# Start-up of the first layer: order of the input tiles, split of the first modulated chunk between ScalarE and VectorE, and the matching waits on TensorE

A Trainium2 kernel in raw Bass, reviewed for correctness before it was run.

## The reference

~~~python
import jax, jax.numpy as jnp
from jax import lax
import numpy as np
D_MODEL = 1024
BATCH = 1
SEQ = 512
DEPTH = 2
GRID_W = 64
CTX_LEN = 256
HEAD_DIM = 64
GROUP_W = D_MODEL // 4
A_HEADS = GROUP_W // HEAD_DIM
A_KV = A_HEADS // 2
B_HEADS = GROUP_W // HEAD_DIM
B_KV = B_HEADS // 2
F_CH = 64
F_GROUPS = GROUP_W // F_CH
R_HEADS = GROUP_W // HEAD_DIM
MIX_W = 4 * GROUP_W
Q_BLOCK = 128
WINDOW = 128
RET_CHUNK = 128
ROPE_THETA = 10000.0
FF_DIM = -(-8 * D_MODEL // (3 * 256)) * 256
ALPHA = (2.0 * DEPTH) ** 0.25
BETA = (8.0 * DEPTH) ** -0.25
NORM_EPS = 1e-6
NEG_INF = -1e30
F32 = jnp.float32
SPLITS = (A_HEADS * HEAD_DIM, A_KV * HEAD_DIM, A_KV * HEAD_DIM,
          B_HEADS * HEAD_DIM, B_KV * HEAD_DIM, B_KV * HEAD_DIM,
          F_GROUPS * F_CH,
          GROUP_W, GROUP_W, GROUP_W, GROUP_W)
SPLIT_IDX = tuple(int(i) for i in np.cumsum(SPLITS)[:-1])
IN_W = sum(SPLITS)
kernel_name = 'hybrid_parallel_group_dit_block'
def layer_norm(x, w=None, b=None):
    xf = x.astype(F32)
    mu = jnp.mean(xf, -1, keepdims=True)
    var = jnp.mean(jnp.square(xf - mu), -1, keepdims=True)
    y = (xf - mu) * lax.rsqrt(var + NORM_EPS)
    if w is not None:
        y = y * w.astype(F32) + b.astype(F32)
    return y.astype(x.dtype)
def rms_norm(x, w):
    xf = x.astype(F32)
    y = xf * lax.rsqrt(jnp.mean(jnp.square(xf), -1, keepdims=True) + NORM_EPS) * w.astype(F32)
    return y.astype(x.dtype)
def modulate(x, shift, scale):
    return layer_norm(x) * (1.0 + scale) + shift
def post_norm(x, y, w, b):
    return layer_norm(ALPHA * x + y, w, b)
def heads(t):
    return t.reshape(t.shape[:-1] + (t.shape[-1] // HEAD_DIM, HEAD_DIM))
def group_q(q, n_kv):
    return q.reshape(q.shape[:2] + (n_kv, q.shape[2] // n_kv, q.shape[3]))
def rope_tables(pos, n_freq):
    inv = ROPE_THETA ** (-jnp.arange(n_freq, dtype=F32) / n_freq)
    ang = pos[:, None] * inv[None, :]
    return jnp.cos(ang), jnp.sin(ang)
def rotate(x, cos, sin):
    f = cos.shape[-1]
    c = cos[None, :, None, :].astype(x.dtype)
    s = sin[None, :, None, :].astype(x.dtype)
    x1, x2 = x[..., :f], x[..., f:]
    return jnp.concatenate([x1 * c - x2 * s, x2 * c + x1 * s], -1)
def rope_2d(x, tab):
    cos_r, sin_r, cos_c, sin_c = tab
    h = x.shape[-1] // 2
    return jnp.concatenate([rotate(x[..., :h], cos_r, sin_r), rotate(x[..., h:], cos_c, sin_c)], -1)
def gqa_attend(q, k, v, sink):
    s = jnp.einsum('bqkgd,bskd->bkgqs', q, k).astype(F32) * (q.shape[-1] ** -0.5)
    if sink is not None:
        snk = jnp.broadcast_to(sink.astype(F32)[None, :, :, None, None], s.shape[:-1] + (1,))
        p = jax.nn.softmax(jnp.concatenate([s, snk], -1), axis=-1)[..., :-1]
    else:
        p = jax.nn.softmax(s, axis=-1)
    o = jnp.einsum('bkgqs,bskd->bqkgd', p.astype(v.dtype), v)
    return o.reshape(o.shape[:2] + (-1,))
def global_attention(q, k, v):
    B, S, KV, G, d = q.shape
    nb = S // Q_BLOCK
    qb = jnp.moveaxis(q.reshape(B, nb, Q_BLOCK, KV, G, d), 1, 0)
    o = lax.map(lambda blk: gqa_attend(blk, k, v, None), qb)
    return jnp.moveaxis(o, 0, 1).reshape(B, S, -1)
def window_attention(q, k, v, k_c, v_c, sink):
    B, S, KV, G, d = q.shape
    nb = S // Q_BLOCK
    w3 = 3 * Q_BLOCK
    lc = k_c.shape[1]
    qb = q.reshape(B, nb, Q_BLOCK, KV, G, d)
    def band(t):
        tp = jnp.pad(t, ((0, 0), (Q_BLOCK, Q_BLOCK), (0, 0), (0, 0))).reshape(B, nb + 2, Q_BLOCK, KV, d)
        return jnp.concatenate([tp[:, :-2], tp[:, 1:-1], tp[:, 2:]], axis=2)
    kw, vw = band(k), band(v)
    scale = d ** -0.5
    s_loc = jnp.einsum('bnqkgd,bnskd->bnkgqs', qb, kw).astype(F32) * scale
    blk = jnp.arange(nb, dtype=jnp.int32)[:, None]
    qpos = blk * Q_BLOCK + jnp.arange(Q_BLOCK, dtype=jnp.int32)[None, :]
    kpos = (blk - 1) * Q_BLOCK + jnp.arange(w3, dtype=jnp.int32)[None, :]
    kp = kpos[:, None, :]
    valid = (jnp.abs(kp - qpos[:, :, None]) <= WINDOW) & (kp >= 0) & (kp < S)
    s_loc = jnp.where(valid[None, :, None, None], s_loc, NEG_INF)
    s_ctx = jnp.einsum('bnqkgd,bskd->bnkgqs', qb, k_c).astype(F32) * scale
    s_snk = jnp.broadcast_to(sink.astype(F32)[None, None, :, :, None, None], s_loc.shape[:-1] + (1,))
    p = jax.nn.softmax(jnp.concatenate([s_loc, s_ctx, s_snk], -1), axis=-1)
    p_loc = p[..., :w3].astype(v.dtype)
    p_ctx = p[..., w3:w3 + lc].astype(v.dtype)
    o = (jnp.einsum('bnkgqs,bnskd->bnqkgd', p_loc, vw)
         + jnp.einsum('bnkgqs,bskd->bnqkgd', p_ctx, v_c))
    return o.reshape(B, S, -1)
def fourier_mix(u, f_mix):
    B, L, _ = u.shape
    ug = u.astype(F32).reshape(B, L, F_GROUPS, F_CH)
    z = jnp.fft.fft2(ug, axes=(1, 3), norm='ortho').real.astype(u.dtype)
    return jnp.einsum('blgc,gce->blge', z, f_mix).reshape(B, L, -1)
def retention_scan(q, k, v, log_g, state0):
    Bn, L, H, _ = q.shape
    n = L // RET_CHUNK
    def chunks(t):
        return t.reshape(Bn, n, RET_CHUNK, H, t.shape[-1]).transpose(1, 0, 3, 2, 4)
    idx = jnp.arange(RET_CHUNK, dtype=F32)
    diff = idx[:, None] - idx[None, :]
    decay_in = jnp.where(diff >= 0, jnp.exp(log_g[:, None, None] * jnp.maximum(diff, 0.0)), 0.0)
    xi = jnp.exp(log_g[:, None] * (idx + 1.0))[None, :, :, None]
    zeta = jnp.exp(log_g[:, None] * (RET_CHUNK - 1.0 - idx))[None, :, :, None]
    g_chunk = jnp.exp(log_g * RET_CHUNK)[None, :, None, None]
    def step(state, blk):
        qi, ki, vi = blk
        inner = jnp.einsum('bhqd,bhsd->bhqs', qi, ki) * decay_in
        o = jnp.einsum('bhqs,bhsv->bhqv', inner, vi) + jnp.einsum('bhqd,bhdv->bhqv', qi, state) * xi
        state = state * g_chunk + jnp.einsum('bhsd,bhsv->bhdv', ki * zeta, vi)
        return state, o
    state, o = lax.scan(step, state0, (chunks(q), chunks(k), chunks(v)))
    return o.transpose(1, 0, 3, 2, 4).reshape(Bn, L, H, v.shape[-1]), state
def retention_state(k, v, log_g):
    L = k.shape[1]
    w = jnp.exp(log_g[:, None] * (L - 1.0 - jnp.arange(L, dtype=F32))[None, :])
    return jnp.einsum('blhd,blhv,hl->bhdv', k, v, w)
def bidir_retention(ql, kl, vl, qc, kc, vc, log_g, need_ctx):
    Bn, _, H, dk = ql.shape
    zeros = jnp.zeros((Bn, H, dk, vl.shape[-1]), F32)
    o_l = 0.0
    o_c = 0.0
    for direction in range(2):
        f = (lambda t: t[:, ::-1]) if direction == 1 else (lambda t: t)
        lg = log_g[direction]
        if need_ctx:
            oc, s_ctx = retention_scan(f(qc), f(kc), f(vc), lg, zeros)
            o_c = o_c + f(oc)
        else:
            s_ctx = retention_state(f(kc), f(vc), lg)
        ol, _ = retention_scan(f(ql), f(kl), f(vl), lg, s_ctx)
        o_l = o_l + f(ol)
    return o_l, (o_c if need_ctx else None)
def retention_out(o, g, gn_w):
    mu = jnp.mean(o, -1, keepdims=True)
    var = jnp.mean(jnp.square(o - mu), -1, keepdims=True)
    on = ((o - mu) * lax.rsqrt(var + NORM_EPS)).reshape(o.shape[:2] + (-1,)) * gn_w.astype(F32)
    return (jax.nn.silu(g.astype(F32)) * on).astype(g.dtype)
def swiglu(h, w_gu, w_dn):
    g, u = jnp.split(h @ w_gu, 2, axis=-1)
    return (jax.nn.silu(g) * u) @ w_dn
def mixer(hl, hc, w_in, a_qn, a_kn, b_sink, f_mix, r_decay, r_gn, w_out, grid_tab, seq_tab, need_ctx):
    pl = jnp.split(hl @ w_in, SPLIT_IDX, axis=-1)
    pc = jnp.split(hc @ w_in, SPLIT_IDX, axis=-1)
    qa = rope_2d(rms_norm(heads(pl[0]), a_qn), grid_tab)
    ka = rope_2d(rms_norm(heads(pl[1]), a_kn), grid_tab)
    ka_c = rms_norm(heads(pc[1]), a_kn)
    va, va_c = heads(pl[2]), heads(pc[2])
    a_l = global_attention(group_q(qa, A_KV), jnp.concatenate([ka, ka_c], 1), jnp.concatenate([va, va_c], 1))
    sink = b_sink.reshape(B_KV, B_HEADS // B_KV)
    qb = rope_2d(heads(pl[3]), grid_tab)
    kb = rope_2d(heads(pl[4]), grid_tab)
    kb_c, vb, vb_c = heads(pc[4]), heads(pl[5]), heads(pc[5])
    b_l = window_attention(group_q(qb, B_KV), kb, vb, kb_c, vb_c, sink)
    f_l = fourier_mix(pl[6], f_mix)
    log_g = jax.nn.log_sigmoid(r_decay.astype(F32))
    cos_t, sin_t = seq_tab
    kscale = HEAD_DIM ** -0.5
    qr = rotate(heads(pl[7]), cos_t, sin_t).astype(F32)
    kr = rotate(heads(pl[8]), cos_t, sin_t).astype(F32) * kscale
    o_l, o_c = bidir_retention(qr, kr, heads(pl[9]).astype(F32),
                               heads(pc[7]).astype(F32), heads(pc[8]).astype(F32) * kscale,
                               heads(pc[9]).astype(F32), log_g, need_ctx)
    r_l = retention_out(o_l, pl[10], r_gn)
    y_l = jnp.concatenate([a_l, b_l, f_l, r_l], -1) @ w_out
    if not need_ctx:
        return y_l, None
    a_c = gqa_attend(group_q(rms_norm(heads(pc[0]), a_qn), A_KV), ka_c, va_c, None)
    b_c = gqa_attend(group_q(heads(pc[3]), B_KV), kb_c, vb_c, sink)
    f_c = fourier_mix(pc[6], f_mix)
    r_c = retention_out(o_c, pc[10], r_gn)
    y_c = jnp.concatenate([a_c, b_c, f_c, r_c], -1) @ w_out
    return y_l, y_c
def setup_inputs(seed: int = 0) -> dict:
    key = jax.random.key(seed)
    ks = jax.random.split(key, 20)
    D = D_MODEL
    def nrm(k, shape, s):
        return jax.random.normal(k, shape, F32) * s
    gamma0 = 1.0 - 2.0 ** (-5.0 - jnp.arange(R_HEADS, dtype=F32))
    decay_logit = jnp.log(gamma0 / (1.0 - gamma0))
    return {
        'x': nrm(ks[0], (BATCH, SEQ, D), 1.0),
        'c': nrm(ks[1], (BATCH, D), 1.0),
        'ctx': nrm(ks[2], (BATCH, CTX_LEN, D), 1.0),
        'c_ctx': nrm(ks[3], (D,), 1.0),
        'w_mod': nrm(ks[4], (DEPTH, D, 6 * D), 0.5 * D ** -0.5),
        'b_mod': nrm(ks[5], (DEPTH, 6 * D), 0.02),
        'w_in': nrm(ks[6], (DEPTH, D, IN_W), D ** -0.5),
        'a_q_norm': 1.0 + nrm(ks[7], (DEPTH, HEAD_DIM), 0.02),
        'a_k_norm': 1.0 + nrm(ks[8], (DEPTH, HEAD_DIM), 0.02),
        'b_sink': nrm(ks[9], (DEPTH, B_HEADS), 0.5),
        'f_mix': nrm(ks[10], (DEPTH, F_GROUPS, F_CH, F_CH), F_CH ** -0.5),
        'r_decay': decay_logit[None, None, :] + nrm(ks[11], (DEPTH, 2, R_HEADS), 0.05),
        'r_gn_w': 1.0 + nrm(ks[12], (DEPTH, GROUP_W), 0.02),
        'w_out': nrm(ks[13], (DEPTH, MIX_W, D), BETA * MIX_W ** -0.5),
        'ln1_w': 1.0 + nrm(ks[14], (DEPTH, D), 0.02),
        'ln1_b': nrm(ks[15], (DEPTH, D), 0.02),
        'w_gate_up': nrm(ks[16], (DEPTH, D, 2 * FF_DIM), D ** -0.5),
        'w_down': nrm(ks[17], (DEPTH, FF_DIM, D), BETA * FF_DIM ** -0.5),
        'ln2_w': 1.0 + nrm(ks[18], (DEPTH, D), 0.02),
        'ln2_b': nrm(ks[19], (DEPTH, D), 0.02),
    }
def reference(x, c, ctx, c_ctx, w_mod, b_mod, w_in, a_q_norm, a_k_norm, b_sink, f_mix, r_decay,
              r_gn_w, w_out, ln1_w, ln1_b, w_gate_up, w_down, ln2_w, ln2_b):
    S = x.shape[1]
    rows = S // GRID_W
    t = jnp.arange(rows * GRID_W, dtype=jnp.int32)
    row = (t // GRID_W).astype(F32)
    col = (t % GRID_W).astype(F32)
    axis_freq = HEAD_DIM // 4
    grid_tab = rope_tables(row, axis_freq) + rope_tables(col, axis_freq)
    seq_tab = rope_tables(t.astype(F32), HEAD_DIM // 2)
    for layer in range(DEPTH):
        need_ctx = layer < DEPTH - 1
        mod_l = jax.nn.silu(c) @ w_mod[layer] + b_mod[layer]
        sh1, sc1, g1, sh2, sc2, g2 = [m[:, None, :] for m in jnp.split(mod_l, 6, axis=-1)]
        mod_c = jax.nn.silu(c_ctx) @ w_mod[layer] + b_mod[layer]
        csh1, csc1, cg1, csh2, csc2, cg2 = jnp.split(mod_c, 6, axis=-1)
        y_l, y_c = mixer(modulate(x, sh1, sc1), modulate(ctx, csh1, csc1), w_in[layer],
                         a_q_norm[layer], a_k_norm[layer], b_sink[layer], f_mix[layer], r_decay[layer],
                         r_gn_w[layer], w_out[layer], grid_tab, seq_tab, need_ctx)
        x = post_norm(x, g1 * y_l, ln1_w[layer], ln1_b[layer])
        x = post_norm(x, g2 * swiglu(modulate(x, sh2, sc2), w_gate_up[layer], w_down[layer]),
                      ln2_w[layer], ln2_b[layer])
        if need_ctx:
            ctx = post_norm(ctx, cg1 * y_c, ln1_w[layer], ln1_b[layer])
            ctx = post_norm(ctx, cg2 * swiglu(modulate(ctx, csh2, csc2), w_gate_up[layer], w_down[layer]),
                            ln2_w[layer], ln2_b[layer])
    return x
_drawn_inputs = setup_inputs
def setup_inputs(seed=0):
    import zlib
    import numpy as np
    out = dict(_drawn_inputs(seed))
    spreads = {}
    factors = {'ctx': 3.921,
     'c_ctx': 2.954,
     'b_mod': 5.306,
     'a_q_norm': 33.922,
     'a_k_norm': 29.09,
     'b_sink': 25.64,
     'r_gn_w': 51.831}
    for name, (base, spread) in spreads.items():
        noise = np.random.default_rng([zlib.crc32(name.encode()), seed]).standard_normal(out[name].shape)
        drawn = base * np.exp(spread * noise) if base else spread * noise
        out[name] = __import__('jax').numpy.asarray(drawn.astype(out[name].dtype))
    for name, factor in factors.items():
        out[name] = (out[name] * factor).astype(out[name].dtype)
    return out
~~~

## The kernel before

This version passed the check below.

Parts that the change does not touch are left out, as marked.

~~~python
from contextlib import ExitStack
import numpy as np
import concourse.bass as bass
from concourse import mybir
ALU = mybir.AluOpType
ACT = mybir.ActivationFunctionType
F32 = mybir.dt.float32
R32 = mybir.dt.float32r
AX = mybir.AxisListType.X
P = 128
D = 1024
DEPTH = 2
CTX, SEQ = 256, 512
TOK = CTX + SEQ
NT = TOK // P
CT = CTX // P
HD = 64
FF = 2816
FC = FF // P
HALF = FC // 2
KC = D // P
GRID_W = 64
ALPHA = (2.0 * DEPTH) ** 0.25
EPS = 1e-6
NEG = -1e30
RING = 8
LAT = list(range(CT, NT))
ALL = list(range(NT))
LATENT_FIRST = LAT + ALL[0:CT]
SEGMENTS = {"win": [4] * 9, "modB": [0] * 8, "modG": [0] * 4, "wout": [4] * 4,
            "gu0": [4] * HALF, "dn0": [4, 4, 3, 3, 4, 4], "gu1": [4] * HALF, "dn1": [4, 4, 3, 4, 4, 3]}
KEPT = (3, 8)
NORM_SPOT = {(0, 1): (4, 7, 7), (0, 2): (3, 6, 6)}
MOD_BLOCKS = {"modA": [0, 1, 2, 3], "modB": [6, 7, 8, 9], "modG": [4, 5], "modC": [10, 11]}
START_TILES = [2, 3, 0, 4, 1, 5]
FIRST_FAST = {(DEPTH - 1, 0): 3, (DEPTH - 1, 1): 0}
STEPS = 7
FAST_FIRST = 4
BY_DVE = (3, 4)
ACT_UNITS = [((DEPTH - 1, "dn1"), 0), ((DEPTH - 1, "dn1"), 1)]
LOADED_WITH = (0, 1, 1, 2, 3, 4, 5)
def is_fast(l, fh, f):
    return f >= FIRST_FAST.get((l, fh), HALF)
def fast_number(l, fh, f):
    return sum(is_fast(l, h, j) for h in range(2) for j in range(HALF) if (h, j) < (fh, f))
def fast_chunks():
    return [(l, h, f) for l in range(DEPTH) for h in range(2) for f in range(HALF) if is_fast(l, h, f)]
def gu_units(l, fh, f):
    return sum(2 if is_fast(l, fh, j) else 1 for j in range(f))
def segment(key):
    if key == (1, "win"):
        return [-4] * 2 + [4] * 7
    if key[1][:2] == "gu":
        fast = [is_fast(key[0], int(key[1][2]), f) for f in range(HALF)]
        return sum(([FAST_FIRST, STEPS - FAST_FIRST] if one else [4] for one in fast), [])
    return SEGMENTS[key[1]]
def fast_part(key, i):
    if key[1][:2] != "gu":
        return None
# ... lines 60 to 85 left out
POOL_ALL, ACT_HIGH, DVE_LOW = range(3)
# ... lines 87 to 96 left out
FFN_MODS = {(0, 0): [(1, "modA", 0), (0, "modC", 0), (1, "modA", 1), (0, "modC", 1)],
# ... lines 98 to 114 left out
FFN_WHEN = ffn_plan()
# ... lines 116 to 147 left out
def build(nc, x, c, ctx_in, c_ctx, w_mod, b_mod, w_in, a_q_norm, a_k_norm, b_sink, f_mix, r_decay,
          r_gn_w, w_out, ln1_w, ln1_b, w_gate_up, w_down, ln2_w, ln2_b, out):
    tab = {k: nc.inline_tensor(v, name="tab_" + k)[tuple(slice(None) for _ in v.shape)] for k, v in tables().items()}
    sums_dram = nc.dram_tensor("weight_sums", (len(fast_chunks()), P, 4, 512), F32, kind="Internal").ap()
    stack = ExitStack()
    with stack:
# ... lines 154 to 161 left out
        X_AT = at[0]
        X = place("resid", [P, NT, D])
        act_hi = place("act_hi", [P, KC, TOK], R32)
        HI_END = at[0]
        act_lo = place("act_lo", [P, KC, TOK], R32)
        LO_END = at[0]
# ... lines 168 to 170 left out
        RING_AT = at[0]
        ring_hi = place("ring_hi", [P, RING, 512], R32)
        ring_lo = place("ring_lo", [P, RING, 512], R32)
        PR = at[0]
        at[0] += 62720
        BR = at[0]
# ... lines 177 to 273 left out
        ps = stack.enter_context(nc.psum_tensor("ps", [P, 8, 512], F32))
        sems = {}
        def sem(*name):
            key = "_".join(str(n) for n in name)
            if key not in sems:
                sems[key] = stack.enter_context(nc.semaphore(key))
# ... lines 280 to 294 left out
        N_CONST = 3
# ... lines 296 to 326 left out
        COL_NO = {item: n for n, item in enumerate([(0, "modA", i) for i in range(4)] + [(0, "modB", i) for i in range(4)]
# ... lines 328 to 336 left out
        GATE_NO = {(l, seg, i): 4 * l + 2 * s + i for l in range(DEPTH) for s, seg in enumerate(("modG", "modC")) for i in range(2)}
        GATE_OUT = {}
# ... lines 339 to 353 left out
        TAIL = LAT[-1]
# ... lines 355 to 470 left out
        SCANS = ((0, 1, 2, 3, 4), (1, 0, 5, 4, 3))
        def state_sums(t):
            return ps[:, 1 + t // 2, (t % 2) * 256:(t % 2) * 256 + 256].rearrange("p (c d e) -> p c d e", c=2, d=2)
        IDLE = ({}, {1: 8, 3: 10})
        MIX_LOADS = ((4, 5, 6, 7, 8), (2, 1, 1, 2, 3))
# ... lines 476 to 479 left out
        T_ORDER = ((1, 0), (1, 1), (3, 0), (3, 1), (2, None), (6, None))
        T_DONE = {1: 2, 3: 4, 2: 5, 6: 6}
# ... lines 482 to 490 left out
        FILL = [(0, "modB", i) for i in range(4)] + [(0, "modG", i) for i in range(2)]
# ... lines 492 to 500 left out
        BIAS_ROWS = [(0, "modC"), (1, "modG"), (1, "modC")]
# ... lines 502 to 512 left out
        MID = (DEPTH - 1, 1)
        IN_HALVES = {MID: (1, 3), (0, 1): (3,)}
# ... lines 515 to 522 left out
        NORMS = [(l, w) for l in range(DEPTH) for w in (1, 2)]
# ... lines 524 to 559 left out
        def _(sp):
# ... lines 561 to 704 left out
            for n, t in enumerate(LAT):
                for h in range(2 if t == TAIL else 1):
                    sp.wait_ge(sem("x_ready"), n + h + 1)
                    part = slice(h * 512, (h + 1) * 512) if t == TAIL else slice(0, D)
                    sp.dma_start(out[0, (t - CT) * P:(t - CT + 1) * P, part], X[:, t, part]).then_inc(sem("out_sent"), 16)
            sp.wait_ge(sem("out_sent"), 16 * (len(LAT) + 1))
        @block.gpsimd
# ... lines 712 to 820 left out
        def _(pe):
# ... lines 822 to 825 left out
            def joined(o, a_hi, a_lo, b_hi, b_lo, first, last):
                nc.tensor.matmul(o, a_hi, b_hi, start=first, stop=False, skip_group_check=True)
                nc.tensor.matmul(o, a_hi, b_lo, start=False, stop=False, skip_group_check=True)
                return nc.tensor.matmul(o, a_lo, b_hi, start=False, stop=last, skip_group_check=True)
            def keep_clock(bank, n):
                for _ in range(n):
                    nc.tensor.matmul(ps[:, bank, 0:P], ident_r[:, :], ident_r[:, :], start=True, stop=True, skip_group_check=True)
# ... lines 833 to 907 left out
            def key_transpose(l, t):
                if t < CT:
                    need(pe, "pre_ready", l, pre_count(l, 3, t))
                else:
                    need(pe, "post_ready", l, pre_count(l, 3, t - CT))
                for k in range(2):
                    mm = nc.tensor.transpose(ps[:, 7, 256 + k * P:256 + (k + 1) * P], k_tok[:, NT - 1 - t, k * P:(k + 1) * P],
                                             ident[:, :])
                mm.then_inc(sem("qk_T"), 1)
            def project(l):
                g = SLOT0[(l, "win")]
                key = (l - 1, 2)
                tp = [0]
                def tpose(b, n, t):
                    nc_ = {0: 3, 1: 3, 2: 4}[b]
                    need(pe, "post_ready", l, pre_count(l, b, n))
                    if tp[0] >= 2:
                        need(pe, "qk_read", l, tp[0] - 1)
                    for k in range(2 if kv_only(l, b, t) else 0, nc_):
                        mm = nc.tensor.transpose(ps[:, 6 + tp[0] % 2, k * P:(k + 1) * P], post[:, tp[0] % 2, k * P:(k + 1) * P], ident[:, :])
                    mm.then_inc(sem("qk_T"), 1)
                    tp[0] += 1
                if l > 0:
                    for n, t in enumerate(block_tiles(l, 0)):
                        wait_low(pe, key, n)
                        for j in range(8):
                            pe.wait_ge(own_ready, j + 1)
                            s, w = slice(t * P, (t + 1) * P), slice(256 if kv_only(l, 0, t) else 0, 512)
                            mm = product(ps[:, t, w], act_hi[:, j, s], act_lo[:, j, s], own_hi[j][:, w], own_lo[j][:, w],
                                         j == 0, j == KC - 1)
                            if j == KC - 1:
                                mm.then_inc(sem("own_used") if n == NT - 1 else sem("win_acc"), 1)
                            if n < 3 and j == 7:
                                transposes(key, 3 + n)
                    g += 8
                if l == 0:
                    keep_clock(2, 26)
                def bank_free(b, t):
                    parts = len(token_parts(l))
                    c, r = divmod(t, 2)
                    if b == 3 and t < 4 and r < parts:
                        need(pe, "gate_silu", l, 2 * r + c + 1)
                    else:
                        pb = min(b, 3) - 1 if t in block_tiles(l, min(b, 3) - 1) else min(b, 3) - 2
                        need(pe, "pre_ready", l, pre_count(l, pb, block_tiles(l, pb).index(t)))
                def slices(b, js, some):
                    tiles = block_tiles(l, b)
                    for j in js:
                        slot = win_last_slot(l, b) - 7 + j
                        slot_wait(pe, slot)
                        numbered = list(enumerate(tiles))
                        if b == 3 and j == 0:
                            numbered.sort(key=lambda x: x[1] < 4)
                        for n, t in numbered:
                            if n not in some:
                                continue
                            if b == 0:
                                pe.wait_ge(sem("start_lo"), j + 2 if j else 1 if t >= CT else 2)
                            elif j == 0:
                                bank_free(b, t)
                            s, w = slice(t * P, (t + 1) * P), slice(256 if kv_only(l, b, t) else 0, 512)
                            mm = product(ps[:, t, w], act_hi[:, j, s], act_lo[:, j, s],
                                         ring_hi[:, slot % RING, w], ring_lo[:, slot % RING, w], j == 0, j == KC - 1)
                            if n == (CT - 1 if b == 0 and j == 0 else numbered[-1][0]):
                                mm.then_inc(ring_used, 1)
                            elif j == KC - 1:
                                mm.then_inc(sem("win_acc"), 1)
                for b in range(1 if l else 0, 3):
                    nt = len(block_tiles(l, b))
                    for j in range(8):
                        if b == 0 and j in (0, 2, 4):
                            n = j // 2 + 1
                            slices(b, [j], LAT[:2] if j == 0 else range(3))
                            start_rows(n, 7 - n % 2)
                            slices(b, [j], LAT[2:] if j == 0 else range(3, nt))
                            if j == 0:
                                slices(b, [j], range(CT))
                            start_columns(n, 7 - n % 2)
                        elif l > 0 and b == 1 and j == 7:
                            slices(b, [j], range(2))
                            tpose(0, 3, block_tiles(l, 0)[3])
                            slices(b, [j], range(2, nt))
# ... lines 990 to 999 left out
                for j in range(4):
                    slot_wait(pe, g)
                    for q in range(2):
                        k = 2 * j + q
                        for c in range(2):
                            w = slice(q * 256 + c * P, q * 256 + (c + 1) * P)
                            for r, (c0, width) in enumerate(token_parts(l)):
# ... lines 1007 to 1009 left out
                                mm = product(ps[:, 2 * c + r, 0:width], ring_hi[:, g % RING, w], ring_lo[:, g % RING, w],
                                             act_hi[:, k, s], act_lo[:, k, s], k == 0, k == KC - 1)
                        if q:
                            mm.then_inc(ring_used, 1)
# ... lines 1014 to 1041 left out
            def attention(l):
# ... lines 1043 to 1047 left out
                def scores(i):
# ... lines 1049 to 1067 left out
                    for c0, k0, m in runs:
                        edge = g == "B" and t >= CT
                        here = [(c0 + (kk - k0) * P, 0 if kk < t else 1) for kk in range(k0, k0 + m) if edge and kk >= CT and kk != t]
                        for a in range(2):
                            last[a] = nc.tensor.matmul(flat[a][:, c0:c0 + m * P], qk[rows[a], b, t * P:(t + 1) * P],
# ... lines 1073 to 1365 left out
            def gate_up(l, fh):
# ... lines 1367 to 1370 left out
                def chunk(g, f):
# ... lines 1372 to 1379 left out
                    for j in range(4):
                        slot_wait(pe, g + j)
                        for q in range(2):
                            k = 2 * j + q
                            for gu in range(2):
                                w = slice(q * 256 + gu * P, q * 256 + (gu + 1) * P)
                                wh, wl = ring_hi[:, (g + j) % RING, w], ring_lo[:, (g + j) % RING, w]
                                for r in range(parts):
# ... lines 1388 to 1391 left out
                                    s = slice(lo_col + r * width, lo_col + (r + 1) * width)
                                    mm = product(o, wh, wl, act_hi[:, k, s], act_lo[:, k, s], k == 0, k == 7)
                        mm.then_inc(ring_used, 1)
                def fast_chunk(g, f):
# ... lines 1396 to 1414 left out
                def part(f, r, last):
                    early = l == DEPTH - 1 and (f, r) == (0, 0)
                    for gu, j in [(gu, j) for h in ((0, 2) if early else (0,)) for gu in range(2)
# ... lines 1418 to 1423 left out
                        for k in (2 * j, 2 * j + 1):
                            w = slice(k % 2 * 256 + gu * P, k % 2 * 256 + (gu + 1) * P)
                            wh, wl = (ring_hi[:, g % RING, w], ring_lo[:, g % RING, w]) if f else (own_hi[j][:, w], own_lo[j][:, w])
                            mm = product(o, wh, wl, act_hi[:, k, s], act_lo[:, k, s], k == 0, k == 7)
                        if last and gu:
                            mm.then_inc(ring_used, 1)
                        if l == DEPTH - 1 and r == 0 and (f, gu, j) in ((0, 1, 2), (1, 1, 0)):
                            transposes((l, 1), 2 + f)
                if fh == 0:
                    key, nt = (l, 1), len(tiles_of(l))
                    n_parts = nt // 2
                    if key == MID:
                        keep_clock(0, 31)
                    rest = list(range(2 if key == MID else 3, nt))
                    steps = [(f, r) for r in range(n_parts) for f in range(2)]
# ... lines 1439 to 1492 left out
                                if n == 0:
                                    arrived(p, j)
                                mm = piece(p, j, t)
                                if n == nt - 1:
                                    mm.then_inc(ring_used, 1)
                    for j in range(max(by_tile, 1), 3 if p == 3 else HALF):
                        if p == 0 and j == 2:
                            mod_gates(l, "modC", 6)
                        arrived(p, j)
                        for n, t in enumerate(tiles):
                            mm = piece(p, j, t)
                            if n == nt - 1:
                                mm.then_inc(ring_used, 1)
                            elif j == HALF - 1:
                                mm.then_inc(sem("dn_acc"), 1)
                    if p == 3:
                        last_pass(l, (l, 2), tiles, "dn", 3, dn_slot(l, 3, 3), 11,
                                  lambda j, s: tuple(h[:, s] for h in hid_slot(3, 3 + j)),
                                  lambda j: need(pe, "hid_split", l, splits_to(3, 3 + j)))
            pe.wait_ge(sem("start_set"), 1)
            pe.wait_ge(sem("c_row_ready"), 1)
            nc.tensor.transpose(ps[:, 2, 0:2 * KC], c_row[:, :], ident[0:2 * KC, 0:2 * KC]).then_inc(sem("c_T"), 1)
            pe.wait_ge(sem("b_in"), 16)
            nc.tensor.transpose(ps[:, 3, 0:DEPTH * 48], b_rows[:, :], ident[0:DEPTH * 48, 0:DEPTH * 48]).then_inc(sem("b_T"), 1)
            for n in range(4):
                start_transposes(n)
            pe.wait_ge(c_ready, 1)
            start_rows(0, 0)
            for n in range(4, NT):
                start_transposes(n)
            start_columns(0, 0)
            for l in range(DEPTH):
                tiles = tiles_of(l)
                project(l)
                attention(l)
                fourier(l)
                retention(l)
                mix_out(l)
                gate_up(l, 0)
                down(l, 0)
                gate_up(l, 1)
                down(l, 1)
        @block.scalar
        def _(act):
            a = nc.scalar
            def mod_gates(l, seg, bank):
                for i, b in enumerate(MOD_BLOCKS[seg]):
                    n = GATE_OUT[(l, seg, i)]
                    for o in range(streams_of((l, seg, i))):
                        act.wait_ge(gate_out, n + o + 1)
                        a.activation(bc[:, o, (b % 2) * 512:(b % 2 + 1) * 512], ps[:, bank + (n + o) % 2, :],
                                     ACT.Copy).then_inc(gate_read, 1)
            def norm_steps(key, tiles):
                last = key == (DEPTH - 1, 2)
                nt = len(tiles)
# ... lines 1548 to 1550 left out
                def sd1(n):
                    t = tiles[n]
                    need(act, "var1", key, n + 1)
                    sd = 20 if last and t == TAIL else 14
                    a.activation(st[:, t, sd:sd + 1], st[:, t, sd - 1:sd], ACT.Sqrt, bias=eps[:, :]).then_inc(sem("sd1"), 1)
                def sd2(n):
                    t = tiles[n]
                    need(act, "sum2", key, n + 1)
                    if n >= 2:
                        need(act, "xn_T", key, n - 1)
                    a.activation(xn[:, n % 2, :], X[:, t, :], ACT.Square, bias=st[:, t, 17:18], scale=-float(D),
                                 accum_out=st[:, t, 30:31]).then_inc(sem("square2"), 1)
                    need(act, "square2", key, n + 1)
                    a.activation(st[:, t, 31:32], st[:, t, 30:31], ACT.Sqrt, bias=eps[:, :],
                                 scale=1.0 / D ** 3).then_inc(sem("sd2"), 1)
                def normalize(n):
                    t = tiles[n]
                    need(act, "scale2", key, n + 1)
                    if n >= 2:
                        need(act, "xn_T", key, n - 1)
                    a.activation(xn[:, n % 2, :], X[:, t, :], ACT.Identity, bias=st[:, t, 33:34],
                                 scale=st[:, t, 32:33]).then_inc(sem("xn_ready"), 1)
                def modulate_blocks(n, blocks):
                    stream = 0 if tiles[n] >= CT else 1
                    for k in blocks:
                        ins = a.activation(h_rows(key, n)[:, k * P:(k + 1) * P], ps[:, 6 + k // 4, (k % 4) * P:(k % 4 + 1) * P],
                                           ACT.Identity, bias=mod_col[:, 2 * which, k, stream:stream + 1],
                                           scale=mod_col[:, 2 * which + 1, k, stream:stream + 1])
                    return ins
                def modulate(n):
# ... lines 1581 to 1584 left out
                def high(n, k0=0, k1=KC):
                    cols = slice(tiles[n] * P, (tiles[n] + 1) * P)
                    a.activation(act_hi[:, k0:k1, cols], h_rows(key, n)[:, k0 * P:k1 * P].rearrange("p (k t) -> p k t", k=k1 - k0),
                                 ACT.Copy).then_inc(sem("h_hi"), 1)
                def h_done(n):
# ... lines 1590 to 1666 left out
            def project(l):
# ... lines 1668 to 1692 left out
                for b in range(3):
                    if b == 1:
                        for n, t in enumerate(block_tiles(l, 0)):
                            need(act, "ssq_ready", l, n + 1)
                            h0 = 4 if kv_only(l, 0, t) else 0
                            a.activation(rms[:, t, h0:], ssq[:, t, h0:], ACT.Sqrt, bias=eps[:, :], scale=1.0 / HD).then_inc(sem("rms_sd"), 1)
                    if b == 2:
                        for n in range(NT - held_back(l, 0), NT):
# ... lines 1701 to 1763 left out
            def attention(l):
# ... lines 1765 to 1786 left out
                def out_hi(i):
                    g, t, b, _ = pairs[i]
                    a.activation(act_hi[:, 2 * "AB".index(g) + b, t * P:(t + 1) * P], ps[:, 7, 0:P], ACT.Copy).then_inc(sem("o_hi"), 1)
                def loads(s):
                    if s == 4:
# ... lines 1792 to 1804 left out
                    if s == 6:
# ... lines 1806 to 1809 left out
                        a.activation(chunk_decay[:, :], lg_half[:, l, :, :].rearrange("p d c -> p (d c)"), ACT.Exp,
                                     scale=float(P)).then_inc(sem("zeta_ready"), 1)
                for s in range(1, total + 3):
                    loads(s)
# ... lines 1814 to 1846 left out
            def ab_copy(l, n):
# ... lines 1848 to 1850 left out
                for half, bank in enumerate(ab_banks(l, 2 * n)):
                    a.activation(four_ab[:, t:t + 2, :].rearrange("p t (c a n) -> p a (t c) n", c=4, a=2)[:, half, :, :],
                                 ps[:, bank, :].rearrange("p (c n) -> p c n", c=8), ACT.Copy,
                                 scale=1.0 if t >= CT else (SEQ / CTX) ** 0.5).then_inc(sem("ab_ready"), 1)
            def fourier(l):
                need_ctx = l < DEPTH - 1
# ... lines 1857 to 1862 left out
                if need_ctx:
                    need(act, "four_done", l, 2)
                    a.activation(four_eo[:, :, 0:CTX], ps[:, 5, :].rearrange("p (c n) -> p c n", c=2), ACT.Copy).then_inc(sem("four_copied"), 1)
                for ch in range(2):
                    need(act, "four_done", l, ch + (3 if need_ctx else 1))
                    a.activation(four_eo[:, ch, CTX:TOK], ps[:, 6 + ch, :], ACT.Copy).then_inc(sem("four_copied"), 1)
                need(act, "four_ready", l, 1)
                live = slice(0 if need_ctx else CTX, TOK)
                for ch in range(2):
                    a.activation(act_hi[:, 4 + ch, live], four_y[:, ch, live], ACT.Copy).then_inc(sem("four_hi"), 1)
            def group_norm(l):
                items = ret_items(l)
# ... lines 1875 to 1893 left out
                def out_hi(c):
                    need(act, "y_ready", l, c + 1)
                    a.activation(act_hi[:, 6 + c, live], gn_x[c][:, live], ACT.Copy).then_inc(sem("y_hi"), 1)
                out_copy(0)
                squares(0)
# ... lines 1899 to 1914 left out
            def hid_high(l, p, q):
                cols = slice(0 if l < DEPTH - 1 else CTX, TOK)
                j = hid_chunk(p, q)
                need(act, "hid_ready", l, p // 2 * HALF + j + 1)
# ... lines 1919 to 1946 left out
            def gate_half(l, fh):
                width, parts = (384, 2) if l < DEPTH - 1 else (512, 1)
                lo_col = 0 if l < DEPTH - 1 else CTX
                g0 = SLOT0[(l, f"gu{fh}")]
                def chunk(f, done, free):
# ... lines 1952 to 1999 left out
                            mod_gates(l, "modC", 6)
                        hid_high(l, p, j)
                        if (l, p, j) == (DEPTH - 1, 2, 6):
                            down_highs(1)
                if fh == 0 and is_fast(l, 1, 0):
                    fast_highs(l, 1, 0)
            for n, t in enumerate(LAT):
                act.dma_start(X[:, t, :], x[0, n * P:(n + 1) * P, :]).then_inc(tile_in[t], 16)
            act.wait_ge(c_in, 32)
            a.activation(c_row[:, :], c_row[:, :], ACT.Silu).then_inc(sem("c_row_ready"), 1)
            act.wait_ge(sem("eps_set"), 1)
            a.activation(silu_warm[:, :], eps[:, :], ACT.Sqrt)
            act.wait_ge(sem("c_T"), 1)
            act.wait_ge(sem("start_set"), 1)
            a.activation(c_pairs[:, 0:2 * KC].rearrange("p (k s) -> p k s", s=2), ps[:, 2, 0:2 * KC].rearrange("p (s k) -> p k s", s=2),
                         ACT.Copy)
            a.activation(c_silu[:, :, :], ps[:, 2, 0:2 * KC].rearrange("p (s k) -> p s k", s=2), ACT.Copy).then_inc(c_ready, 1)
            def start_row_read(n, bank):
                act.wait_ge(sem("start_mod_used"), 2 * n + 2)
                if n >= 2:
                    act.wait_ge(col_out, n - 1)
                a.activation(mod_rows[:, n % 2, :], ps[:, bank, :], ACT.Copy).then_inc(sem("start_rows_ready"), 1)
            def modulate(k):
                cols, s0 = slice(CTX, TOK), slice(0, CTX)
                a.activation(xnT[:, k, cols], xnT[:, k, cols], ACT.Identity, bias=mod_col[:, 0, k, 0:1],
                             scale=mod_col[:, 1, k, 0:1]).then_inc(sem("start_h"), 1)
                if k == 0:
                    act.wait_ge(sem("start_h"), 1)
                    a.activation(act_hi[:, k, cols], xnT[:, k, cols], ACT.Copy).then_inc(sem("start_hi"), 1)
                a.activation(xnT[:, k, s0], xnT[:, k, s0], ACT.Identity, bias=mod_col[:, 0, k, 1:2],
                             scale=mod_col[:, 1, k, 1:2]).then_inc(sem("start_h"), 1)
                act.wait_ge(sem("start_h"), 2 * k + 2)
                rest = slice(0, CTX if k == 0 else TOK)
                a.activation(act_hi[:, k, rest], xnT[:, k, rest], ACT.Copy).then_inc(sem("start_hi"), 1)
            for step in range(NT + 2):
                if step < NT:
                    t = START_TILES[step]
                    act.wait_ge(sem("start_var"), step + 1)
                    a.activation(st[:, t, 31:32], st[:, t, 30:31], ACT.Sqrt, bias=eps[:, :]).then_inc(sem("start_sd"), 1)
                if step == NT:
                    start_row_read(0, 0)
                n = step - 2
                if n >= 0:
                    t = START_TILES[n]
                    act.wait_ge(sem("start_T"), n + 1)
                    for q in range(2):
                        ins = a.activation(xnT[:, 4 * q:4 * q + 4, t * P:(t + 1) * P],
                                           ps[:, 4 + 2 * (n % 2) + q, :].rearrange("p (k t) -> p k t", t=P), ACT.Copy)
                    ins.then_inc(sem("start_raw"), 1)
            act.wait_ge(sem("start_raw"), NT)
            for k in range(KC):
                if k % 2 == 0:
                    act.wait_ge(col_read, k // 2 + 1)
                modulate(k)
                if k in (1, 3, 5):
                    start_row_read(k // 2 + 1, 7 - (k // 2 + 1) % 2)
            load_layer(0)
            act.wait_ge(sem("lg_in"), 16)
            a.activation(lg_raw[:, :, :, :], lg_raw[:, :, :, :], ACT.Exp, scale=-1.0).then_inc(sem("lg_exp"), 1)
            act.wait_ge(sem("lg_exp"), 1)
            a.activation(lg_raw[:, :, :, :], lg_raw[:, :, :, :], ACT.Ln, bias=1.0).then_inc(sem("lg_ln"), 1)
            for l in range(DEPTH):
                tiles = tiles_of(l)
                nt = len(tiles)
# ... lines 2064 to 2086 left out
        def _(dve):
# ... lines 2088 to 2094 left out
            def done(ins, name):
                raised[name] = raised.get(name, 0) + 1
                ins.then_inc(sem(name), 1)
                dve.wait_ge(sem(name), raised[name])
            def low(dst, src, high):
                return v.tensor_tensor(dst, src, high.bitcast(F32), ALU.subtract)
            def residual(l, seg, p, n, t, nt, last_slot, half, fresh):
# ... lines 2102 to 2105 left out
                cols = slice(half * 512, half * 512 + 512)
                link(v.tensor_tensor(y, y, bc[:, 0 if t >= CT else 1, cols], ALU.mult))
                if fresh:
                    ins = v.scalar_tensor_tensor(X[:, t, cols], X[:, t, cols], ALPHA, y, ALU.mult, ALU.add)
# ... lines 2110 to 2125 left out
            def norm_steps(key, tiles, first):
# ... lines 2127 to 2130 left out
                def low_part(n):
                    if not last and 0 <= n < len(tiles):
                        need(dve, "h_hi", key, low_count(key, n))
                        c = slice(tiles[n] * P, (tiles[n] + 1) * P)
                        done(low(act_lo[:, :, c], h_rows(key, n).rearrange("p (k t) -> p k t", k=KC), act_hi[:, :, c]), "low_ready")
                def low_half(n, h):
                    need(dve, "h_hi", key, low_count(key, n) - 1 + h)
                    c = slice(tiles[n] * P, (tiles[n] + 1) * P)
                    k = slice(4 * h, 4 * h + 4)
                    done(low(act_lo[:, k, c], h_rows(key, n)[:, h * 512:(h + 1) * 512].rearrange("p (k t) -> p k t", k=4),
                             act_hi[:, k, c]), "low_ready")
                def modulate_half(n):
                    if last or not 0 <= n < len(tiles) or not shared_modulation(key, n):
                        return
                    need(dve, "xn_T", key, n + 1)
                    if n >= 2:
                        wait_low(dve, key, n - 2)
                    stream = 0 if tiles[n] >= CT else 1
                    for k in range(4):
                        ins = v.tensor_scalar(h_rows(key, n)[:, k * P:(k + 1) * P], ps[:, 6, k * P:(k + 1) * P],
                                              mod_col[:, 2 * which + 1, k, stream:stream + 1],
                                              mod_col[:, 2 * which, k, stream:stream + 1], ALU.mult, ALU.add)
                    done(ins, "h_half")
                def affine(n):
# ... lines 2155 to 2394 left out
            def attention(l):
# ... lines 2396 to 2403 left out
                def out_low(i):
                    g, t, b, _ = pairs[i]
                    ch, c = 2 * "AB".index(g) + b, slice(t * P, (t + 1) * P)
                    need(dve, "o_hi", l, i + 1)
                    low(act_lo[:, ch, c], ps[:, 7, 0:P], act_hi[:, ch, c]).then_inc(sem("o_lo"), 1)
                columns, late_keys = attn_columns(l), attn_keys(l)
                turn, read, beside, keys_at = attn_plan(l)
# ... lines 2411 to 2536 left out
            def t_lows(l):
                k0, k1 = slice(0, 512), slice(512, D)
                done(v.tensor_tensor(hbuf[:, :, k1], hbuf[:, :, k1], hbuf[:, :, k0], ALU.subtract), "t_ready")
                for n, (i, j) in enumerate(T_ORDER):
# ... lines 2541 to 2543 left out
                    hi_, lo_ = (t_part(x, j) for x in fast_right(i))
                    done(low(lo_, t_source(i, j), hi_), "t_done")
            def fast_lows(l, fh, f, which):
                u, g, c = gu_unit(l, fh, f), gu_slot(l, fh, f), fast_number(l, fh, f)
                for i in which:
                    dve.wait_ge(ring_used, g + i - 7)
                    need(dve, "fast_hi", l, STEPS * c + i + 1)
                    done(low(ring_lo[:, (g + i) % RING, :], fast_left(u, i), ring_hi[:, (g + i) % RING, :]), "fast_lo")
            def fast_half(l, fh, f, between):
                g, c = gu_slot(l, fh, f), fast_number(l, fh, f)
# ... lines 2554 to 2570 left out
            def up_half(l, fh):
                width, parts = (384, 2) if l < DEPTH - 1 else (512, 1)
                lo_col = 0 if l < DEPTH - 1 else CTX
                def chunk(j):
                    e, pat = j % 2, dict(r=2 if is_fast(l, fh, j) else parts if fh or j > 1 else len(tiles_of(l)) // 2)
# ... lines 2576 to 2635 left out
            def start_columns(n, bank):
                dve.wait_ge(col_out, n + 1)
                bias = b_col[:, 0:2 * KC].rearrange("p (w k) -> p w k", w=2)[:, :, 2 * n:2 * n + 2]
                done(v.tensor_tensor(mod_col[:, 0:2, 2 * n:2 * n + 2, :],
                                     ps[:, bank, 0:8].rearrange("p (w k s) -> p w k s", w=2, k=2),
                                     bias.unsqueeze(3).to_broadcast([P, 2, 2, 2]), ALU.add), "col_read")
            v.memset(ones[:, :], 1.0)
            v.memset(c_pairs[:, 2 * KC:], 0.0)
            done(v.memset(eps[:, :], EPS), "eps_set")
            for step in range(NT + 1):
                if step < NT:
                    t = START_TILES[step]
                    dve.wait_ge(tile_in[t], 16)
                    half_stats(t, 17, 0)
                    link(half_stats(t, 17, 1))
                    variance(t, 17, "start_var")
                if step == 0:
                    start_constants()
                if step == 3:
                    start_bias()
                n = step - 1
                if n >= 0:
                    t = START_TILES[n]
                    dve.wait_ge(sem("start_sd"), n + 1)
                    link(v.reciprocal(st[:, t, 32:33], st[:, t, 31:32]))
                    done(v.scalar_tensor_tensor(st[:, t, 33:34], st[:, t, 29:30], -1.0, st[:, t, 32:33],
                                                ALU.mult, ALU.mult), "start_scale")
            for k in range(KC):
                if k % 2 == 0:
                    start_columns(k // 2, (0, 6, 7, 6)[k // 2])
                for e, cols in ((1, slice(CTX, TOK)), (2, slice(0, CTX))) if k == 0 else ((k + 2, slice(0, TOK)),):
                    dve.wait_ge(sem("start_hi"), e)
                    done(low(act_lo[:, k, cols], xnT[:, k, cols], act_hi[:, k, cols]), "start_lo")
            dve.wait_ge(const_in, 16 * N_CONST)
            done(v.tensor_copy(mask_r[:, :, :], mask[:, :, :]), "mask_set")
            prepare(0)
            dve.wait_ge(sem("lg_ln"), 1)
            v.tensor_scalar_mul(lg[:, :, 0, :], lg_raw[:, :, 0, :], -1.0)
            v.tensor_copy(lg[:, :, 1, :], lg_raw[:, :, 1, :])
            for e in range(2):
                s = slice(e * HD, (e + 1) * HD)
                ins = v.tensor_scalar_mul(lg_half[s, :, :, :], lg_raw[s, :, :, :].rearrange("p l d (c a) -> p l d c a", a=2)[:, :, :, :, e], -1.0)
            done(ins, "lg_set")
            for l in range(DEPTH):
                tiles = tiles_of(l)
                nt = len(tiles)
                project(l)
                attention(l)
                retention(l)
                dve.wait_ge(gate_read, gates_done(l, "modG"))
                last = SLOT0[(l, "wout")] + 7
                for n, t in enumerate(tiles):
                    residual(l, "wout", 0, n, t, nt, last, 0, True)
                    if l < DEPTH - 1:
                        link(half_stats(t, 0, 0))
# ... lines 2691 to 2704 left out
_INS = ["x", "c", "ctx", "c_ctx", "w_mod", "b_mod", "w_in", "a_q_norm", "a_k_norm", "b_sink", "f_mix", "r_decay",
        "r_gn_w", "w_out", "ln1_w", "ln1_b", "w_gate_up", "w_down", "ln2_w", "ln2_b"]
_OUTS = [((1, SEQ, D), "float32")]
def kernel(**inputs):
# ... lines 2709 to 2714 left out
    for name in _INS:
        a = _np.ascontiguousarray(inputs[name])
        arrays[f"in_{name}_dram"] = a
        args.append(nc.dram_tensor(f"in_{name}_dram", a.shape, _mybir.dt.from_np(a.dtype), kind="ExternalInput").ap())
    for i, (shape, dtype) in enumerate(_OUTS):
        dt = _mybir.dt.from_np(_np.dtype(dtype))
        args.append(nc.dram_tensor(f"out_{i}_dram", shape, dt, kind="ExternalOutput").ap())
# ... lines 2722 to 2726 left out
~~~

## The change

The change shortens the time from input load to the first projection matmul. Latent tiles move earlier in `START_TILES`. VectorE modulates and splits the latent columns of chunk 0 in two parts as soon as their transposes have been copied, so tiles 2 and 3 can start before the last context tile is ready. The first modulation row block is read and turned into columns earlier, and the clock-keeping matmuls drop from 26 to 6 because the gap they filled is shorter.

~~~diff
--- before.py
+++ after.py
@@ -31,9 +31,12 @@
             "gu0": [4] * HALF, "dn0": [4, 4, 3, 3, 4, 4], "gu1": [4] * HALF, "dn1": [4, 4, 3, 4, 4, 3]}
 KEPT = (3, 8)
 NORM_SPOT = {(0, 1): (4, 7, 7), (0, 2): (3, 6, 6)}
 MOD_BLOCKS = {"modA": [0, 1, 2, 3], "modB": [6, 7, 8, 9], "modG": [4, 5], "modC": [10, 11]}
-START_TILES = [2, 3, 0, 4, 1, 5]
+START_TILES = [2, 3, 4, 0, 5, 1]
+START_PARTS = ((2, slice(CTX, CTX + 256)), (5, slice(CTX + 256, TOK)))
+def first_low(t):
+    return 3 if t < CT else 1 if t < CT + 2 else 2
 FIRST_FAST = {(DEPTH - 1, 0): 3, (DEPTH - 1, 1): 0}
 STEPS = 7
 FAST_FIRST = 4
 BY_DVE = (3, 4)
@@ -940,9 +943,9 @@
                             if n < 3 and j == 7:
                                 transposes(key, 3 + n)
                     g += 8
                 if l == 0:
-                    keep_clock(2, 26)
+                    keep_clock(2, 6)
                 def bank_free(b, t):
                     parts = len(token_parts(l))
                     c, r = divmod(t, 2)
                     if b == 3 and t < 4 and r < parts:
@@ -961,9 +964,9 @@
                         for n, t in numbered:
                             if n not in some:
                                 continue
                             if b == 0:
-                                pe.wait_ge(sem("start_lo"), j + 2 if j else 1 if t >= CT else 2)
+                                pe.wait_ge(sem("start_lo"), j + 3 if j else first_low(t))
                             elif j == 0:
                                 bank_free(b, t)
                             s, w = slice(t * P, (t + 1) * P), slice(256 if kv_only(l, b, t) else 0, 512)
                             mm = product(ps[:, t, w], act_hi[:, j, s], act_lo[:, j, s],
@@ -1513,15 +1516,16 @@
             pe.wait_ge(sem("c_row_ready"), 1)
             nc.tensor.transpose(ps[:, 2, 0:2 * KC], c_row[:, :], ident[0:2 * KC, 0:2 * KC]).then_inc(sem("c_T"), 1)
             pe.wait_ge(sem("b_in"), 16)
             nc.tensor.transpose(ps[:, 3, 0:DEPTH * 48], b_rows[:, :], ident[0:DEPTH * 48, 0:DEPTH * 48]).then_inc(sem("b_T"), 1)
-            for n in range(4):
+            for n in range(3):
                 start_transposes(n)
             pe.wait_ge(c_ready, 1)
             start_rows(0, 0)
+            start_transposes(3)
+            start_columns(0, 0)
             for n in range(4, NT):
                 start_transposes(n)
-            start_columns(0, 0)
             for l in range(DEPTH):
                 tiles = tiles_of(l)
                 project(l)
                 attention(l)
@@ -2020,24 +2024,22 @@
                     act.wait_ge(col_out, n - 1)
                 a.activation(mod_rows[:, n % 2, :], ps[:, bank, :], ACT.Copy).then_inc(sem("start_rows_ready"), 1)
             def modulate(k):
                 cols, s0 = slice(CTX, TOK), slice(0, CTX)
-                a.activation(xnT[:, k, cols], xnT[:, k, cols], ACT.Identity, bias=mod_col[:, 0, k, 0:1],
-                             scale=mod_col[:, 1, k, 0:1]).then_inc(sem("start_h"), 1)
-                if k == 0:
-                    act.wait_ge(sem("start_h"), 1)
-                    a.activation(act_hi[:, k, cols], xnT[:, k, cols], ACT.Copy).then_inc(sem("start_hi"), 1)
+                if k:
+                    a.activation(xnT[:, k, cols], xnT[:, k, cols], ACT.Identity, bias=mod_col[:, 0, k, 0:1],
+                                 scale=mod_col[:, 1, k, 0:1]).then_inc(sem("start_h"), 1)
                 a.activation(xnT[:, k, s0], xnT[:, k, s0], ACT.Identity, bias=mod_col[:, 0, k, 1:2],
                              scale=mod_col[:, 1, k, 1:2]).then_inc(sem("start_h"), 1)
-                act.wait_ge(sem("start_h"), 2 * k + 2)
+                act.wait_ge(sem("start_h"), 2 * k + 1)
                 rest = slice(0, CTX if k == 0 else TOK)
                 a.activation(act_hi[:, k, rest], xnT[:, k, rest], ACT.Copy).then_inc(sem("start_hi"), 1)
             for step in range(NT + 2):
                 if step < NT:
                     t = START_TILES[step]
                     act.wait_ge(sem("start_var"), step + 1)
                     a.activation(st[:, t, 31:32], st[:, t, 30:31], ACT.Sqrt, bias=eps[:, :]).then_inc(sem("start_sd"), 1)
-                if step == NT:
+                if step == 5:
                     start_row_read(0, 0)
                 n = step - 2
                 if n >= 0:
                     t = START_TILES[n]
@@ -2662,9 +2664,16 @@
                                                 ALU.mult, ALU.mult), "start_scale")
             for k in range(KC):
                 if k % 2 == 0:
                     start_columns(k // 2, (0, 6, 7, 6)[k // 2])
-                for e, cols in ((1, slice(CTX, TOK)), (2, slice(0, CTX))) if k == 0 else ((k + 2, slice(0, TOK)),):
+                if k == 0:
+                    for n, cols in START_PARTS:
+                        dve.wait_ge(sem("start_raw"), n)
+                        link(v.tensor_scalar(xnT[:, k, cols], xnT[:, k, cols], mod_col[:, 1, k, 0:1], mod_col[:, 0, k, 0:1],
+                                             ALU.mult, ALU.add))
+                        link(v.tensor_copy(act_hi[:, k, cols], xnT[:, k, cols]))
+                        done(low(act_lo[:, k, cols], xnT[:, k, cols], act_hi[:, k, cols]), "start_lo")
+                for e, cols in ((1, slice(0, CTX)),) if k == 0 else ((k + 1, slice(0, TOK)),):
                     dve.wait_ge(sem("start_hi"), e)
                     done(low(act_lo[:, k, cols], xnT[:, k, cols], act_hi[:, k, cols]), "start_lo")
             dve.wait_ge(const_in, 16 * N_CONST)
             done(v.tensor_copy(mask_r[:, :, :], mask[:, :, :]), "mask_set")
~~~

## The check

The check is the build for the chip, then a run in the instruction-level simulator with its race detector on. The run must end, and the outputs must be finite and agree with the reference within bounds. The ways it can end:

A. it passes
B. a data race: two accesses to the same memory (SBUF, PSUM or DRAM) that nothing orders, a PSUM bank conflict among them
C. a semaphore race: a wait that different increments can meet, or an increment or clear that is not ordered with a wait and can change what the wait sees
D. deadlock or hang: instructions wait on each other for ever, whether the build finds the cycle, the simulator stops, or the run times out
E. NaN or inf turns up in an output or on the way
F. wrong values: finite, but they differ from the reference by more than the check allows
G. a read of memory that was never written or still holds another tile's data, or an access out of bounds
H. the build refuses the kernel: no space, an operand or instruction that the hardware rules do not allow, or a check of the builder such as low-precision accumulation
I. the chip stops the program with an error

## The review, before the run

**Semaphore counts.**
- `start_lo` now rises three times for k=0 (256:512, 512:768, context) and once for each later k. That gives k+3, matching `j + 3` and `first_low` (1, 2, 3).
- `start_hi` rises once per k, and VectorE waits for 1 and then `k + 1`.
- `start_h` is 1 after k=0 and 2k+1 after k, matching `act.wait_ge(sem("start_h"), 2 * k + 1)`.
- Each of these has one incrementing engine in the code shown. A wait on an old total in an omitted line would break, but none is visible.

**Tile order.** With `[2, 3, 4, 0, 5, 1]`, `start_raw` 2 means tiles 2 and 3 are in `xnT`, and 5 means tiles 4 and 5 are too. `START_PARTS` is correct for the data.

**xnT and act_hi.** VectorE owns chunk 0, columns 256:768. ScalarE's `modulate(0)` now touches only 0:256. ScalarE's late raw copies of tiles 5 and 1 write columns outside part one. The three VectorE steps are ordered by `link` and `done`. Scale and shift use `mod_col[:, 1]` and `mod_col[:, 0]`, as ScalarE did. Other code already copies into an R32 tile on VectorE (`mask_r`).

**Deadlock.**
- ScalarE reads the rows at step 5, before copying n=3. It needs `start_mod_used` 2, which TensorE gives after transposes 0..2.
- Transposes 3 precede `start_columns(0, 0)`, so ScalarE's n=3 copy can proceed.
- Transposes 4 reuse banks 4 and 5, whose n=2 copy is at step 4. No cycle is visible.

**PSUM banks 0, 2, 3.** Bank 0 goes rows, ScalarE read, columns, VectorE read, then tile 0's product behind `start_lo` 3. Bank 2 was read before `c_ready`. Bank 3's bias read comes before `start_lo` 1 in VectorE order. All are ordered.

**Banks 4 and 5.** The last transposes here are n=4. Products of tiles 4 and 5 wait for `start_lo` 2, which follows `start_raw` 5. Safe.

**Banks 6 and 7, the least trusted place.** The last transposes, n=5 (context tile 1), go to banks `4 + 2 * (n % 2) + q`, which are 6 and 7. ScalarE copies them at step 7 and raises `start_raw` to 6.

After those transposes TensorE runs `keep_clock(2, 6)`, the products of tiles 2 and 3, and then `start_rows(n, 7 - n % 2)` with n=1. That call writes bank 6.

Before the change, the first product waited for `start_lo` 1. That followed `start_hi` 1, which followed `act.wait_ge(sem("start_raw"), NT)`, so all six copies were finished before bank 6 was written.

Now `start_lo` 1 follows only `start_raw` 2 and `start_columns(0)`. The column path proves that ScalarE reached the row read in step 5. It does not prove that the copies in steps 6 and 7 ran. The first wait that implies all six is `start_lo` 3, used for the context tiles after `start_rows(1, 6)`.

So ScalarE's read of bank 6 for n=5 and TensorE's write of bank 6 have no visible order. ScalarE's next semaphore use for that block, `start_mod_used` 4, orders only its later row read.

In practice the six clock matmuls and two tile products probably outlast the bank 6 copy, so values may come out right. A detector that follows semaphore ordering still reports the pair. The Trainium skill's page on PSUM describes TensorE writing a bank and quadrant while ScalarE reads it as a collision error, which the hardware does not arbitrate.

The body of `start_rows` is not shown. A wait there on `start_raw` 6, reached only for n=1, would close this, but the earlier version had no need of one, and the change adds none.

**Numerics and bounds.** The formulas are unchanged and slices stay within 768 columns. The high/low split is the same with another engine doing the copy.

Chances: A 0.27, B 0.62, C 0.02, D 0.03, E 0.01, F 0.02, G 0.01, H 0.01, I 0.01.
Forecast: B

## The result

The version failed with a data race.

~~~text
PsumBankConflict: PSUM bank conflict (core 0): PE WRITE(ps) and the earlier Activation READ(ps) both use PSUM bank 6, partitions 0-31, and nothing orders them: the earlier instruction is Activation instruction #26 and engine PE is only synchronized with Activation instructions through #23. Two engines may not access one 2048-byte PSUM bank within the same 32-partition quadrant at the same time, reads included and whether or not their bytes overlap (here partitions 0-127 on Activation and 0-31 on PE): the bank is one single-ported RAM per partition and the hardware does not arbitrate. On trn2 the NEFF runs to completion and NRT reports TRAINIUM_NC_ERROR_TYPE_PSUM_COLLISION (NRT_EXEC_COMPLETED_WITH_ERR, code 1004), a colliding read can return corrupted data and a colliding Activation or DVE write is mostly dropped; measured for every pairing of a PE write, an Activation read or write and a DVE read or write in one block, clean across quadrants and across banks. Order the two with a semaphore wait, or put them on different banks. (neuron-cc's scheduler fences such pairs, in a pass concourse does not run; Tile serializes the accesses to each PSUM bank.)
Prior Instruction I-13528 : ACT Activation wait:S[start_T]>=6 out=[dt.float32@xnT_143_set+128:[[6144, 128], [768, 4], [1, 128]]] in=[dt.float32@ps_set+3072:[[4096, 128], [1, 512]], 0, 1, 0] func=ActivationFunctionType.Copy 
Current Instruction I-3079 :  PE Matmult wait:S[start_mod_in_2]>=32 out=[dt.float32@ps_set+3072:[[4096, 32], [1, 512]]] in=[dt.float32@start_mod2_147_set:[[2048, 128], [1, 512]], dt.float32@c_pairs_152_set:[[48, 128], [1, 32]]] start_tensor_calc=True stop_tensor_calc=False tile_size=(128, 32) tile_position=(0, 0) 
~~~

## The repair

A later version passed the same check. Against the failing version:

~~~diff
--- before.py
+++ after.py
@@ -975,18 +975,20 @@
                                 mm.then_inc(ring_used, 1)
                             elif j == KC - 1:
                                 mm.then_inc(sem("win_acc"), 1)
                 for b in range(1 if l else 0, 3):
                     nt = len(block_tiles(l, b))
                     for j in range(8):
                         if b == 0 and j in (0, 2, 4):
                             n = j // 2 + 1
                             slices(b, [j], LAT[:2] if j == 0 else range(3))
+                            if j == 0:
+                                pe.wait_ge(sem("start_raw"), NT)
                             start_rows(n, 7 - n % 2)
                             slices(b, [j], LAT[2:] if j == 0 else range(3, nt))
                             if j == 0:
                                 slices(b, [j], range(CT))
                             start_columns(n, 7 - n % 2)
                         elif l > 0 and b == 1 and j == 7:
                             slices(b, [j], range(2))
                             tpose(0, 3, block_tiles(l, 0)[3])
                             slices(b, [j], range(2, nt))
~~~

## Why

The pair in the message can be placed in the code.

**The ScalarE side.** The prior instruction reads `ps_set+3072`. With 512 floats per bank, 3072 / 512 = 6, so it is bank 6. It writes `xnT` at offset 128, which is the columns of tile 1, and it carries `start_T>=6`. That is the `n = 5` copy with `q = 0`: `START_TILES[5]` is 1, and the bank is `4 + 2 * (n % 2) + q` = 6.

**The TensorE side.** The later matmul reads `start_mod2` and `c_pairs` and writes 32 partitions of bank 6. It is in `start_rows(n, 7 - n % 2)`, called in `project(0)` at `j == 0`, where `n` is 1 and the bank is 6. The body of `start_rows` is not printed. ScalarE waits for two `start_mod_used` per row block, so the suffix 2 fits the first piece of block 1.

**What TensorE knows of ScalarE.** Count ScalarE's DMA and activation instructions from one:

- Four input DMAs and four activations are #1 to #8.
- Steps 0 and 1 give one `Sqrt` each, #9 and #10.
- Steps 2, 3 and 4 give three each, #11 to #19.
- Step 5 gives the `Sqrt` #20, the row read #21 and the `n = 3` copies #22 and #23.
- Step 6 gives #24 and #25, and step 7 gives #26 and #27.

So #26 is the `n = 5` copy, and the known limit #23 is the last `n = 3` copy. `start_transposes(5)` writes the same two banks as `n = 3`, so a wait there would give that limit, but its body is not printed.

**How the order was lost.** Before the change, the first product waited for `start_lo` 1. VectorE raised it after `start_hi` 1, which ScalarE raised only after `act.wait_ge(sem("start_raw"), NT)`. So TensorE had all six tile copies behind it before it reached `start_rows(1, 6)`.

The change makes VectorE produce the first latent part itself:

- `START_PARTS` starts with `(2, slice(CTX, CTX + 256))`.
- `dve.wait_ge(sem("start_raw"), n)` therefore needs only the first two tiles' copies.
- `first_low` lets tiles 2 and 3 go at `start_lo` 1.

TensorE then multiplies those tiles and enters `start_rows(1, 6)`. VectorE's other waits reach ScalarE's `Sqrt` #20, and the first column step reaches the row read #21. Nothing reaches #26. The first value that implies `start_raw` 6 is `start_lo` 3, which is needed only by the context products placed after `start_rows`.

**The repair.** `pe.wait_ge(sem("start_raw"), NT)` stands before `start_rows` at `j == 0`. The sixth increment is on #27, and ScalarE runs in order, so #26 has also finished. This restores the lost edge and cures the race; it does not merely hide it. The products of `LAT[:2]` are still issued before the wait, so the early start is kept.

The wait cannot close a cycle. The `n = 5` copy needs `start_T` 6, and the transposes that raise it come before `project` in TensorE's order.

The later row blocks need no such wait. At `j` = 2 and 4, products that wait for `start_lo` 5 and 7 come first, and both values follow ScalarE's `start_raw` wait. The `if j == 0` guard only keeps the wait to the one place that needs it. The repair touches nothing else, and it passed the check.

The evidence does not settle whether the two accesses overlapped in time.

## On a chip

It could do harm on a chip whenever the matmul runs while ScalarE is still copying bank 6: the Trainium skill's PSUM page says the hardware neither arbitrates nor stalls, ends the run with status 1004, and mostly gives the colliding reader wrong data. Here that data would be tile 1's transposed rows in `xnT`. Whether the two meet in time on a chip is not run.

## The review in hindsight

The review forecast B and named the same pair: ScalarE's `n = 5` copy from bank 6 against TensorE's `start_rows(1, 6)`.

The deciding step was to ask what `start_lo` 1 had implied before the change and what it implies after. The review states that earlier "all six copies were finished before bank 6 was written", and that now "`start_lo` 1 follows only `start_raw` 2 and `start_columns(0)`". It then found that `start_lo` 3, the first value to imply all copies, is waited for only after `start_rows`.

It also saw that the unprinted body of `start_rows` had needed no such wait before and that the change added none.

There is one real flaw. The paragraph heading doubts "Banks 6 and 7", but bank 7 is never closed. Its next write shown is `start_rows(2, 7)` at `j == 2`, and the products just before that call wait for `start_lo` 5. That value follows ScalarE's wait for all six copies, so bank 7 was safe.

The remark that the matmuls "probably outlast the bank 6 copy" has no figures behind it and does not bear on the forecast.

## What to carry to other kernels

When a change lets a consumer start earlier, by a smaller semaphore value or, as here with `start_lo` 1, because the same value is raised after fewer steps, list everything the old wait implied, not only the data it was named for. Here the old wait also ordered an unrelated reuse of a PSUM bank. For each bank read or written after the weakened wait, find the last access by each other engine, read or write, and the wait that now covers it. If there is none, put a wait for that access directly before the reuse, which keeps the earlier start of the work in front of it, and check that the new wait closes no cycle.
